# A change to a kernel

A Trainium2 kernel in raw Bass. Each change is traced through the code before it is run; then its result is given, and at the end why.

## The inputs

From the reference program:

~~~python
D_MODEL = 1024
BATCH = 1
SEQ = 256
DEPTH = 2
GDN_HEADS = 4
GDN_HEAD_DIM = 128
GDN_WIDTH = GDN_HEADS * GDN_HEAD_DIM
GDN_CONV = 4
GDN_CHUNK = 64
RWKV_HEADS = 8
RWKV_HEAD_DIM = 64
RWKV_WIDTH = RWKV_HEADS * RWKV_HEAD_DIM
RWKV_W_LORA = 64
RWKV_A_LORA = 64
RWKV_G_LORA = 128
RWKV_IN = 3 * RWKV_WIDTH + RWKV_W_LORA + RWKV_A_LORA + RWKV_G_LORA
SB_HEADS = 8
SB_HEAD_DIM = 64
SB_WIDTH = SB_HEADS * SB_HEAD_DIM
SB_BLOCK = 128
N_BRANCH = 3
IN_SPLITS = (3 * GDN_WIDTH, GDN_WIDTH, GDN_HEADS, GDN_HEADS, RWKV_IN, 3 * SB_WIDTH, N_BRANCH * D_MODEL)
D_IN = 3 * GDN_WIDTH + GDN_WIDTH + 2 * GDN_HEADS + RWKV_IN + 3 * SB_WIDTH + N_BRANCH * D_MODEL
D_FF_DENSE = 2816
N_EXPERTS = 8
TOP_K = 2
D_FF_EXPERT = 3584
N_DENSE_LAYERS = (DEPTH + 1) // 2
N_MOE_LAYERS = DEPTH // 2
RMS_EPS = 1e-6
GN_EPS = 64e-5
L2_EPS = 1e-6
kernel_name = "hybrid_gdn_rwkv7_stickbreak_moe"
~~~

The reference program's inputs, by name, type and shape:

~~~text
x: float32 [1, 256, 1024]
norm_mix_g: float32 [2, 1024]
w_in: float32 [2, 1024, 8456]
gdn_conv_w: float32 [2, 4, 1536]
gdn_a_log: float32 [2, 4]
gdn_dt_bias: float32 [2, 4]
gdn_norm_g: float32 [2, 128]
rwkv_mu: float32 [2, 1792]
rwkv_w0: float32 [2, 512]
rwkv_w2: float32 [2, 64, 512]
rwkv_a0: float32 [2, 512]
rwkv_a2: float32 [2, 64, 512]
rwkv_g2: float32 [2, 128, 512]
rwkv_k_k: float32 [2, 512]
rwkv_k_a: float32 [2, 512]
rwkv_r_k: float32 [2, 8, 64]
rwkv_ln_g: float32 [2, 512]
rwkv_ln_b: float32 [2, 512]
w_branch_gdn: float32 [2, 512, 1024]
w_branch_rwkv: float32 [2, 512, 1024]
w_branch_sb: float32 [2, 512, 1024]
w_out: float32 [2, 1024, 1024]
norm_ffn_g: float32 [2, 1024]
ffn_w_gate: float32 [1, 1024, 2816]
ffn_w_up: float32 [1, 1024, 2816]
ffn_w_down: float32 [1, 2816, 1024]
router_w: float32 [1, 1024, 8]
moe_w_gate: float32 [1, 8, 1024, 3584]
moe_w_up: float32 [1, 8, 1024, 3584]
moe_w_down: float32 [1, 8, 3584, 1024]
final_norm_g: float32 [1024]
~~~

## The kernel

This version passes the check below. Parts that the changes do not touch are left out, as marked.

~~~python
import math
from contextlib import ExitStack
import concourse.bass as bass
from concourse import mybir
F32 = mybir.dt.float32
I32 = mybir.dt.int32
ALU = mybir.AluOpType
ACT = mybir.ActivationFunctionType
AX_X = mybir.AxisListType.X
P = 128
D = 1024
KD = D // P
T = 256
NT = T // P
C = 64
NCH = T // C
DEPTH = 2
GH = 4
RP = 4
GW = 512
O_Z, O_BA, O_RW, O_SB, O_GATE = 1536, 2048, 2056, 3848, 5384
RW_TILES = 14
FFD, FFE, NE = 2816, 3584, 8
# ... lines 24 to 34 stand in the diff
    def __init__(self, handle, per_layer):
        self.handle, self.per_layer, self.given = handle, per_layer, 0
    def by(self, ins, n=1):
        self.given += n
        return ins.then_inc(self.handle, n)
    def wait(self, eng, layer, count):
        value = layer * self.per_layer + count
        if value > 0:
            eng.wait_ge(self.handle, value)
def build(nc, a, out):
    ctx = ExitStack()
    with ctx:
        def sb(name, shape, dt=F32):
            return ctx.enter_context(nc.sbuf_tensor(name, shape, dt))
        def sem(name):
            return ctx.enter_context(nc.semaphore(name))
        signals = []
        def sig(name, per_layer):
            s = Signal(sem(name), per_layer)
            signals.append((name, s))
            return s
        x = sb("x", [P, NT, D])
        hn = sb("hn", [P, NT, D])
        hnT = sb("hnT", [P, KD, T])
        oT = sb("oT", [P, 3, GH, T])
        ident = sb("ident", [P, P])
# ... lines 61 to 64 left out
        before = sb("before", [P, P])
# ... lines 66 to 73 left out
        slots_iota = sb("slots_iota", [P, CAP])
# ... lines 75 to 88 left out
        def region(floats, at=None):
            start = top[0] if at is None else at
            assert start + floats <= ring_floats + arena_floats, (start, floats, ring_floats + arena_floats)
            top[0] = max(top[0], start + floats) if at is None else top[0]
            return pool[:, start:start + floats]
        def slot(n):
            return pool[:, n * SLOT:(n + 1) * SLOT]
        banks = [ctx.enter_context(nc.psum_tensor(f"bank{i}", [P, 512], F32)) for i in range(8)]
        proj, B = banks[:2], banks[2:]
        stage = region(2 * 2 * 260).rearrange("p (b t n) -> p b t n", b=2, t=2)
        X = region(1024).rearrange("p (i n) -> p i n", i=8)
# ... lines 100 to 103 left out
        qkv = region(12 * T).rearrange("p (j t) -> p j t", j=12)
        zT = region(GH * T).rearrange("p (h t) -> p h t", h=GH)
        kb = region(1024).rearrange("p (t h n) -> p t h n", t=NT, h=GH)
        kdec = region(1024).rearrange("p (t h n) -> p t h n", t=NT, h=GH)
        vb = region(1024).rearrange("p (t h n) -> p t h n", t=NT, h=GH)
        qdec = region(1024).rearrange("p (t h n) -> p t h n", t=NT, h=GH)
        EE = region(2048).rearrange("p (t k h n) -> p t k h n", t=NT, k=2, h=GH)
        U = region(1024).rearrange("p (t h n) -> p t h n", t=NT, h=GH)
        wT = region(1024).rearrange("p (t h n) -> p t h n", t=NT, h=GH)
        VN = region(1024).rearrange("p (t h n) -> p t h n", t=NT, h=GH)
# ... lines 114 to 120 stand in the diff
        hl = region(RW_TILES * T).rearrange("p (j t) -> p j t", j=RW_TILES)
        lw = region(1024).rearrange("p (t n) -> p t n", t=NT)
        aT = region(1024).rearrange("p (j t) -> p j t", j=RP)
# ... lines 124 to 130 stand in the diff
        g4_at = shared + RW_TILES * T + 4096 + 2048
        rsq = pool[:, g4_at:g4_at + 1024].rearrange("p (j t) -> p j t", j=RP)
        rtmp = pool[:, g4_at + 1024:g4_at + 2048].rearrange("p (j t) -> p j t", j=RP)
# ... lines 134 to 152 left out
        mT = region(KD * T).rearrange("p (j t) -> p j t", j=KD)
        gate = region(1024).rearrange("p (b n) -> p b n", b=2)
        mtmp = region(512)
        top[0] = MRING * SLOT
        ffT = region(22 * T).rearrange("p (j t) -> p j t", j=22)
# ... lines 158 to 164 stand in the diff
        selwT = region(T)
        ye = region(D)
        fgain = region(D)
        rt = region(NT * 16 * NE).rearrange("p (t k e) -> p t k e", t=NT, k=16)
        rs = region(64)
# ... lines 170 to 176 stand in the diff
        fgain_loaded = sem("fgain_loaded")
        consts_ready = sem("consts_ready")
        pool_step = sem("pool_step")
        vec_mm = sem("vec_mm")
        vec_ready = sem("vec_ready")
        slot_loaded = [sem(f"slot{i}_loaded") for i in range(MRING)]
        out_stored = sem("out_stored")
        dve_step = sem("dve_step")
        act_step = sem("act_step")
        loads = []
        slot_count = [0] * MRING
        slot_last = [None] * MRING
        turn = [0]
        def add_load(src, view, ring=RING):
            s = turn[0] % ring
            turn[0] = s + 1
            slot_count[s] += 1
            loads.append((src, view, s, slot_count[s], slot_last[s]))
            slot_last[s] = len(loads) - 1
            return len(loads) - 1
        tiled = lambda w: w.rearrange("(k p) n -> p k n", p=P)
        L = []
        for l in range(DEPTH):
# ... lines 200 to 225 stand in the diff
            k, m = loads[n][1]
            return slot(loads[n][2])[:, 0:k * m].rearrange("p (k n) -> p k n", k=k)
        xnorm_ready = sig("xnorm_ready", 4)
        hnT_mm = sig("hnT_mm", 8)
        hnT_ready = sig("hnT_ready", 8)
        proj_mm = sig("proj_mm", 45)
        raw_ready = sig("raw_ready", 13)
        raw_used = sig("raw_used", 13)
        zt_ready = sig("zt_ready", 2)
# ... lines 235 to 321 left out
        qk_ready = sig("qk_ready", 4)
        oc_ready = sig("oc_ready", 4)
        sv_ready = sig("sv_ready", 2)
        gate_ready = sig("gate_ready", 12)
        merge_step = sig("merge_step", 12)
        xo_mm = sig("xo_mm", 4)
        xo_ready = sig("xo_ready", 4)
# ... lines 329 to 335 stand in the diff
        oneh_ready = sem("oneh_ready")
        rank_mm = sem("rank_mm")
        passes_ready = sem("passes_ready")
        sel_ready = sem("sel_ready")
        gather_mm = sem("gather_mm")
        xg_ready = sem("xg_ready")
        selT_mm = sem("selT_mm")
# ... lines 343 to 348 stand in the diff
        fin_ready = sem("fin_ready")
        frms_ready = sem("frms_ready")
        margin_ready = sem("margin_ready")
        seld = sem("sel_parts_ready")
        all_added = sem("all_added")
        marg_exp = sem("marg_exp")
        def over(ap, n):
            return ap.unsqueeze(2).to_broadcast([ap.shape[0], ap.shape[1], n])
# ... lines 357 to 359 left out
        hid_base = DEPTH * proj_mm.per_layer
        down_base = down_mm.per_layer
# ... lines 362 to 443 left out
        def _(pe):
            mm = pe.matmul
            def arrived(n):
                pe.wait_ge(slot_loaded[loads[n][2]], 16 * loads[n][3])
            def release(n, signal):
                freed[n] = (signal.handle, signal.given)
            readers = []
            def proj_bank(l, reader, count):
                n = len(readers)
                readers.append((reader, l, count))
                if n >= 2:
                    signal, ll, c = readers[n - 2]
                    signal.wait(pe, ll, c)
                return proj[n % 2]
            def proj_tiles(l, n, reader, count):
                arrived(n)
                w = weights(n)
                tiles = loads[n][1][1] // P
                for j in range(0, tiles, 2):
                    ps = proj_bank(l, reader, count + j // 2 + 1)
                    for s in range(2):
                        for k in range(KD):
                            ins = mm(ps[:, s * T:(s + 1) * T], w[:, k, (j + s) * P:(j + s + 1) * P], hnT[:, k, :],
                                     start=(k == 0), stop=(k == KD - 1))
                    proj_mm.by(ins)
                release(n, proj_mm)
# ... lines 470 to 478 left out
            def solver(l, run):
# ... lines 480 to 484 left out
                for b in range(1, 6):
# ... lines 486 to 496 left out
                    for g in range(2):
# ... lines 498 to 503 left out
                            ins = mm(B[4 + g][:, i * P:(i + 1) * P], Y[:, 4 * g + i, :], XT[:, 4 * g + i, :],
                                     start=True, stop=True)
# ... lines 506 to 512 stand in the diff
                    for k in range(KD):
                        ins = mm(B[4][:, 8 * t:8 * t + 8], hnT[:, k, t * P:(t + 1) * P], weights(n)[:, k, :],
# ... lines 515 to 521 stand in the diff
                        mm(B[5][:, 16 + 8 * t + j:17 + 8 * t + j], square[:, j, t * P:(t + 1) * P], ones[:, 0:1],
                           start=True, stop=True)
# ... lines 524 to 573 left out
                for c in range(NCH):
# ... lines 575 to 580 left out
                    for h in range(GH):
                        mm(B[t][rows, h * P:(h + 1) * P], qdec[:, t, h, rows], S[:, h, :], start=(h == 0), stop=False,
                           skip_group_check=True)
# ... lines 584 to 588 left out
                    if c % 2:
                        for h in range(GH):
                            ins = mm(B[t][:, h * P:(h + 1) * P], EE[:, t, 1, h, :], VN[:, t, h, :], start=False,
                                     stop=(h == GH - 1), skip_group_check=True)
                        o_mm.by(ins)
                for t in range(NT):
                    on_ready.wait(pe, l, t + 1)
                    for h in range(GH):
                        ins = pe.transpose(B[2 + t][:, h * P:(h + 1) * P], on[:, t, h, :], ident[:])
# ... lines 598 to 604 stand in the diff
                    u_mm.by(mm(B[t][:, :], hl[0:64, 12, t * P:(t + 1) * P], lora[0:64, l, :], start=True, stop=True))
                for q in range(2):
# ... lines 607 to 620 left out
                for q in range(2):
# ... lines 622 to 628 left out
                    for t in range(NT):
                        for k in range(2):
                            bank = (B[4], B[5], B[0], B[1])[2 * t + k]
# ... lines 632 to 641 left out
                    for t in range(NT):
                        for j in range(2):
                            for e in range(2):
# ... lines 645 to 649 left out
                                bank = B[2 + i % 2]
# ... lines 651 to 676 left out
                    for c in range(NCH):
# ... lines 678 to 689 left out
                        for j in range(2 if c < NCH - 1 else 0):
                            cs = slice(j * P, (j + 1) * P)
# ... lines 692 to 695 left out
                        if c % 2:
                            for j in range(2):
                                for e in range(2):
                                    i = 4 * t + 2 * j + e
                                    cs = slice(j * P + 64 * e, j * P + 64 * e + 64)
                                    mm(ybank[:, cs], G4[:, i, 3, :], TK[:, t, 3, cs], start=False, stop=False,
                                       skip_group_check=True)
# ... lines 703 to 714 left out
                for t in range(NT):
                    for j in range(RP):
# ... lines 717 to 733 stand in the diff
                def scores(h):
                    j, e = h // 2, h % 2
                    rows = slice(64 * e, 64 * e + 64)
                    bank = B[h % 4]
                    if h >= 4:
                        att_raw.wait(pe, l, h - 3)
                    mm(bank[:, 0:T], qkT[rows, 4 + j, 0:P], qkT[rows, j, :], start=True, stop=False,
                       skip_group_check=True)
                    z_scores.by(mm(bank[:, T:T + P], qkT[rows, 4 + j, P:T], qkT[rows, j, P:T], start=False, stop=False,
                                   skip_group_check=True))
                def sums(h):
                    bank = B[h % 4]
                    sp_ready.wait(pe, l, h + 1)
                    mm(bank[:, 0:384], neg_suffix[:], sp[:, h % 2, :], start=False, stop=False, skip_group_check=True)
                    loga_mm.by(mm(bank[:, P:T], neg_ones[:], sp[:, h % 2, T:T + P], start=False, stop=True,
                                  skip_group_check=True))
                def values(h):
                    j, e = h // 2, h % 2
                    bank = B[4 + j % 2]
# ... lines 753 to 755 left out
                    rows = slice(64 * e, 64 * e + 64)
                    cs = slice(64 * h, 64 * h + 64)
                    mm(bank[rows, 0:T], sv[:, 0, cs], att[:, h % 2, 0:T], start=True, stop=False, skip_group_check=True)
                    ins = mm(bank[rows, P:T], sv[:, 1, cs], att[:, h % 2, T:T + P], start=False, stop=True,
                             skip_group_check=True)
                    pv_mm.by(ins)
                scores(0)
                for h in range(8):
                    if h < 7:
                        scores(h + 1)
# ... lines 766 to 801 stand in the diff
                    arrived(n)
                    for t in range(NT):
                        for half in range(2):
                            ins = mm(B[2 * t + half][:, :], ffT[:, f, t * P:(t + 1) * P],
                                     weights(n)[:, i, half * 512:half * 512 + 512], start=(f == 0),
                                     stop=(f == FFD // P - 1))
                    if i == loads[n][1][0] - 1:
                        down_mm.by(ins)
                        release(n, down_mm)
                former = None
                for c, (g, u, d) in enumerate(L[l]["ffn"]):
                    arrived(g)
# ... lines 814 to 820 stand in the diff
                            for k in range(KD):
                                ins = mm(proj[f % 2][:, s * T:(s + 1) * T], w[:, k, i * P:(i + 1) * P], hnT[:, k, :],
                                         start=(k == 0), stop=(k == KD - 1))
                        ff_mm.by(ins)
                        if former:
                            down_tile(*former)
                        former = (f, d, i)
                    release(g, ff_mm)
                    release(u, ff_mm)
                down_tile(*former)
            def routing():
                for t in range(NT):
                    for k in range(KD):
                        ins = mm(B[4][:, NE * t:NE * t + NE], hnT[:, k, t * P:(t + 1) * P], router_w[:, k, :],
                                 start=(k == 0), stop=(k == KD - 1))
# ... lines 836 to 838 left out
                mm(B[5][:, 0:NE], before[:], oh[0], start=True, stop=True)
                mm(B[5][:, NE:2 * NE], before[:], oh[1], start=True, stop=False)
# ... lines 841 to 899 stand in the diff
                ins = pe.transpose(B[5][:, P * l:P * l + V_ROWS], vec_rows[0:V_ROWS, l, :], ident[0:V_ROWS, 0:V_ROWS])
            ins.then_inc(vec_mm, 1)
            for l in range(DEPTH):
                transposes_of_hn(l, 0)
                hnT_ready.wait(pe, l, 4)
                if l == 0:
                    pe.wait_ge(vec_ready, 1)
                    pe.wait_ge(par_loaded, 16 * (6 * DEPTH + 1))
# ... lines 908 to 920 left out
        def _(act):
# ... lines 922 to 939 left out
            def stage_raw(l, first, n, i0):
                for i in range(n):
                    proj_mm.wait(act, l, first + i + 1)
# ... lines 943 to 957 left out
            def deltanet(l):
# ... lines 959 to 962 left out
                for i in range(2):
                    proj_mm.wait(act, l, 6 + i + 1)
# ... lines 965 to 1062 left out
            def attention(l):
                ob_ready.wait(act, l, 2)
                for i in range(4):
                    proj_mm.wait(act, l, 15 + i + 1)
                    qk_ready.by(A(qkT[:, 2 * i:2 * i + 2, :], proj_view(l, 15 + i), ACT.Copy,
                                  scale=0.125 if i < 2 else 1.0))
                for t in range(NT):
                    proj_mm.wait(act, l, 19 + t + 1)
# ... lines 1071 to 1090 left out
            def merge(l):
                for m in range(12):
                    proj_mm.wait(act, l, 21 + 2 * m + 1)
                    if m >= 2:
                        merge_step.wait(act, l, m - 1)
# ... lines 1096 to 1103 left out
            act.wait_ge(par_loaded, 16 * (6 * DEPTH + 1))
            for l in range(DEPTH):
# ... lines 1106 to 1111 left out
                merge(l)
                rms(l, 1)
                if l == 0:
                    dense_ffn(l)
            act.wait_ge(margin_ready, 1)
            A(rs[:, 8:10], rs[:, 4:6], ACT.Exp).then_inc(marg_exp, 1)
# ... lines 1118 to 1128 stand in the diff
            link(ins)
            link(A(stat[:, 34:36], stat[:, 32:34], ACT.Ln, scale=1.0 / D, bias=eps_c[:, 0:1]))
            A(stat[:, 36:38], stat[:, 34:36], ACT.Exp, scale=-0.5).then_inc(frms_ready, 1)
        @block.vector
        def _(v):
# ... lines 1134 to 1138 left out
            tt, ts, stt = v.tensor_tensor, v.tensor_scalar, v.scalar_tensor_tensor
            heads = lambda bank: bank.rearrange("p (h n) -> p h n", h=4)
            def vec(l, row, n=1):
                return vecs[:, l, row:row + n]
# ... lines 1143 to 1164 left out
            def deltanet(l):
                link(v.memset(stage[:, :, :, 0:4], 0.0))
                for i in range(6):
                    raw_ready.wait(v, l, i + 1)
                    for tap in range(4):
                        for s in range(2):
                            j = 2 * i + s
                            src = stage[:, i % 2, s, 1 + tap:1 + tap + T]
# ... lines 1173 to 1251 left out
                for t in range(NT):
                    onT_mm.wait(v, l, t + 1)
                    zt_ready.wait(v, l, 2)
                    oa_ready.by(stt(oT[:, 0, :, t * P:(t + 1) * P], heads(B[2 + t][:, :]), vec(l, V_GNG),
                                    zT[:, :, t * P:(t + 1) * P], ALU.mult, ALU.mult))
            def rwkv(l):
                for i in range(7):
                    raw_ready.wait(v, l, 6 + i + 1)
# ... lines 1260 to 1353 left out
            def merge(l):
                for m in range(12):
                    jj = (m % 4) * 2
                    gate_ready.wait(v, l, m + 1)
                    proj_mm.wait(v, l, 22 + 2 * m + 1)
                    bank = proj[(l * proj_mm.per_layer + 22 + 2 * m) % 2][:, :].rearrange("p (s t) -> p s t", s=2)
# ... lines 1360 to 1366 left out
                for half in range(2):
                    for t in range(NT):
                        xo_mm.wait(v, l, 2 * half + t + 1)
                        cs = slice(512 * half, 512 * half + 512)
                        xo_ready.by(tt(x[:, t, cs], x[:, t, cs], B[2 * half + t][:, :], ALU.add))
            def dense_ffn(l):
# ... lines 1373 to 1375 left out
                down_mm.wait(v, 0, down_mm.per_layer)
                for t in range(NT):
                    for half in range(2):
                        cs = slice(512 * half, 512 * half + 512)
# ... lines 1380 to 1382 left out
            def routing():
# ... lines 1384 to 1413 left out
                for t in range(NT):
                    link(stt(rt[:, t, 10, :], rt[:, 0, 8, :], float(CAP), B[5][:, NE * t:NE * t + NE], ALU.mult, ALU.add))
# ... lines 1416 to 1418 left out
                for i in range(MAX_PASSES):
                    link(ts(rt[0:1, 0, 11, :], rt[0:1, 0, 7, :], float(i) + 0.5, None, ALU.is_le))
                    link(v.tensor_reduce(table[0:1, i + 1:i + 2], rt[0:1, 0, 11, :], AX_X, ALU.add))
                link(v.tensor_copy(table[0:1, 0:1], rt[0:1, 0, 7, NE - 1:NE]))
# ... lines 1423 to 1464 stand in the diff
            v.wait_ge(consts_ready, 1)
            v.wait_ge(par_loaded, 16 * (6 * DEPTH + 1))
            for l in range(DEPTH):
# ... lines 1468 to 1471 left out
                merge(l)
# ... lines 1473 to 1477 left out
            v.memset(rs[:, 60:61], 0.0).then_inc(all_added, 1)
            v.wait_ge(frms_ready, 1)
            v.wait_ge(fgain_loaded, 16)
            for t in range(NT):
                stt(x[:, t, :], x[:, t, :], stat[:, 36 + t:37 + t], fgain, ALU.mult, ALU.mult).then_inc(fin_ready, 1)
        @block.sync
        def _(sp_):
            for t in range(NT):
                sp_.dma_start(x[:, t, :], a["x"][0, t * P:(t + 1) * P, :]).then_inc(x_loaded, 16)
# ... lines 1487 to 1496 left out
            def load(n):
                src, _, s, _, former = loads[n]
                if former is not None:
                    sp_.wait_ge(*freed[former])
                if n == L[0]["ffn_first"]:
                    xo_ready.wait(sp_, 0, 4)
                sp_.dma_start(weights(n), src).then_inc(slot_loaded[s], 16)
            for n in range(RING):
                load(n)
            for l in range(DEPTH):
                sp_.dma_start(lora[0:64, l, :], a["rwkv_w2"][l]).then_inc(par_loaded, 16)
                sp_.dma_start(lora[64:128, l, :], a["rwkv_a2"][l]).then_inc(par_loaded, 16)
                sp_.dma_start(g2[:, l, :], a["rwkv_g2"][l]).then_inc(par_loaded, 16)
                sp_.dma_start(w0[:, l, :], a["rwkv_w0"][l].partition_broadcast(P)).then_inc(par_loaded, 16)
                sp_.dma_start(head_scalars[:, l, 0, :], a["gdn_a_log"][l].partition_broadcast(P)).then_inc(par_loaded, 16)
                sp_.dma_start(head_scalars[:, l, 1, :], a["gdn_dt_bias"][l].partition_broadcast(P)).then_inc(par_loaded, 16)
            sp_.dma_start(router_w[:], a["router_w"][0].rearrange("(k p) n -> p k n", p=P)).then_inc(par_loaded, 16)
            for n in range(RING, n_loads):
                load(n)
            for n in slot_last:
                sp_.wait_ge(*freed[n])
            xo_ready.wait(sp_, DEPTH - 1, 4)
            sp_.dma_start(fgain, a["final_norm_g"].partition_broadcast(P)).then_inc(fgain_loaded, 16)
            sp_.wait_ge(passes_ready, 1)
# ... lines 1521 to 1541 stand in the diff
            sp_.dma_start(out[0, 0:P, :], x[:, 0, :]).then_inc(out_stored, 16)
            sp_.wait_ge(fin_ready, 2)
# ... lines 1544 to 1550 stand in the diff
        'router_w', 'moe_w_gate', 'moe_w_up', 'moe_w_down', 'final_norm_g']
def kernel(**inputs):
# ... lines 1553 to 1566 left out
~~~

## The check

Each version is built for the chip and then run in the instruction-level simulator with its race detector on. The run must end, and the outputs must be finite and agree with the reference within bounds. A version can fail by a data race, a semaphore race, a deadlock, NaN or inf, wrong values, a read of memory that it has not written, or a refusal by the build. The simulator fills memory that was never written with NaN and refuses most reads of bytes that still belong to an earlier tile.

## Change 1, to the kernel above

~~~diff
--- before.py
+++ after.py
@@ -24,11 +24,13 @@
 RMS_EPS, L2_EPS, GN_EPS = 1e-6, 1e-6, 64e-5
 W_FACTOR = 0.6065306597126334
 NEG = -1e30
-CAP = 96
+CAP = 80
 MAX_PASSES = 2 * T // CAP + NE
-SLOT = 4096
-RING = 3
-MRING = 7
+SLOT = 2048
+RING = 6
+MRING = 14
+FT = FFE // P
+SW = 256
 V_NMG, V_NFG, V_CONV, V_MU, V_A0, V_KK, V_KA, V_RK, V_LNG, V_LNB, V_GNG = 0, 8, 16, 64, 78, 82, 86, 90, 94, 98, 102
 V_ROWS = 103
 class Signal:
@@ -114,7 +116,6 @@
         S = region(512).rearrange("p (h n) -> p h n", h=GH)
         on = region(1024).rearrange("p (t h n) -> p t h n", t=NT, h=GH)
         gdn_top = top[0]
-        square = X
         square = pool[:, ring_floats + 1040:ring_floats + 1040 + 2048].rearrange("p (j t) -> p j t", j=8)
         diag = pool[:, ring_floats + 1040 + 2048:ring_floats + 1040 + 4096].rearrange("p (t k h n) -> p t k h n", t=NT, k=2, h=GH)
         top[0] = shared
@@ -124,7 +125,6 @@
         bonus = region(1024).rearrange("p (j t) -> p j t", j=RP)
         kkT = region(1024).rearrange("p (j t) -> p j t", j=RP)
         TK = region(2048).rearrange("p (t k n) -> p t k n", t=NT, k=4)
-        E = TK
         E = pool[:, shared + RW_TILES * T + 4096:shared + RW_TILES * T + 4096 + 1536].rearrange(
             "p (t j k n) -> p t j k n", t=NT, j=2, k=3)
         G4 = region(4096).rearrange("p (i k n) -> p i k n", i=8, k=4)
@@ -158,7 +158,8 @@
         sg = region(512).rearrange("p (b n) -> p b n", b=2)
         top[0] = MRING * SLOT
         xgT = region(KD * CAP).rearrange("p (k n) -> p k n", k=KD)
-        heT = region(28 * CAP).rearrange("p (j n) -> p j n", j=28)
+        heT = region(FT * CAP).rearrange("p (j n) -> p j n", j=FT)
+        yT = region(KD * CAP).rearrange("p (j n) -> p j n", j=KD)
         sge = region(2 * CAP).rearrange("p (b n) -> p b n", b=2)
         sel = region(NT * CAP).rearrange("p (t n) -> p t n", t=NT)
         selw = region(NT * CAP).rearrange("p (t n) -> p t n", t=NT)
@@ -170,7 +171,6 @@
         table = region(32)
         selb = region(NT * CAP).rearrange("p (t n) -> p t n", t=NT)
         pass_expert = sb("pass_expert", [1, 32], I32)
-        assert MRING * SLOT >= 0
         vec_loaded = sem("vec_loaded")
         par_loaded = sem("par_loaded")
         x_loaded = sem("x_loaded")
@@ -200,26 +200,26 @@
             it = {}
             def cols(lo, n, w=tiled(a["w_in"][l])):
                 return add_load(w[:, :, lo:lo + n], (KD, n))
-            it["qkv"] = [cols(512 * i, 512) for i in range(3)]
+            it["qkv"] = [cols(SW * i, SW) for i in range(6)]
             it["ba"] = cols(O_BA, 8)
-            it["z"] = cols(O_Z, 512)
-            it["rw"] = [cols(O_RW + 512 * i, 512) for i in range(3)] + [cols(O_RW + 1536, 256)]
-            it["sb"] = [cols(O_SB + 512 * i, 512) for i in range(3)]
+            it["z"] = [cols(O_Z + SW * i, SW) for i in range(2)]
+            it["rw"] = [cols(O_RW + SW * i, SW) for i in range(7)]
+            it["sb"] = [cols(O_SB + SW * i, SW) for i in range(6)]
             it["merge"] = []
             for b, name in enumerate(("w_branch_gdn", "w_branch_rwkv", "w_branch_sb")):
-                it["merge"].append([(cols(O_GATE + b * D + 512 * i, 512),
-                                     add_load(tiled(a[name][l])[:, :, 512 * i:512 * i + 512], (4, 512)))
-                                    for i in range(2)])
-            it["out"] = [add_load(tiled(a["w_out"][l])[:, :, 512 * i:512 * i + 512], (KD, 512)) for i in range(2)]
+                for i in range(2):
+                    lo = O_GATE + b * D + 512 * i
+                    it["merge"].append((cols(lo, SW), add_load(tiled(a[name][l])[:, :, 512 * i:512 * i + 512], (4, 512)),
+                                        cols(lo + SW, SW)))
+            it["out"] = [add_load(tiled(a["w_out"][l])[:, :, SW * i:SW * i + SW], (KD, SW)) for i in range(4)]
             if l == 0:
                 it["ffn_first"] = len(loads)
                 it["ffn"] = []
-                for f in range(0, FFD, 512):
-                    n = min(512, FFD - f)
+                for f in range(0, FFD, SW):
                     it["ffn"].append((
-                        add_load(tiled(a["ffn_w_gate"][0])[:, :, f:f + n], (KD, n), MRING),
-                        add_load(tiled(a["ffn_w_up"][0])[:, :, f:f + n], (KD, n), MRING),
-                        add_load(tiled(a["ffn_w_down"][0][f:f + n, :]), (n // P, D), MRING)))
+                        add_load(tiled(a["ffn_w_gate"][0])[:, :, f:f + SW], (KD, SW), MRING),
+                        add_load(tiled(a["ffn_w_up"][0])[:, :, f:f + SW], (KD, SW), MRING),
+                        add_load(tiled(a["ffn_w_down"][0][f:f + SW, :]), (SW // P, D), MRING)))
             L.append(it)
         n_loads = len(loads)
         def weights(n):
@@ -329,7 +329,7 @@
         ff_mm = sig("ff_mm", 22)
         ff_silu = sig("ff_silu", 22)
         ff_ready = sig("ff_ready", 22)
-        down_mm = sig("down_mm", 6)
+        down_mm = sig("down_mm", 11)
         fx_ready = sig("fx_ready", 1)
         once = [ff_mm, ff_silu, ff_ready, down_mm, fx_ready]
         logit_mm = sem("logit_mm")
@@ -343,6 +343,8 @@
         selT_ready = sem("selT_ready")
         he_silu = sem("he_silu")
         he_ready = sem("he_ready")
+        yT_ready = sem("yT_ready")
+        y_tok_mm = sem("y_tok_mm")
         ye_ready = sem("ye_ready")
         sc_mm = sem("sc_mm")
         sc_added = sem("sc_added")
@@ -506,7 +508,7 @@
                         x_mm.by(ins)
             def deltanet(l):
                 for i, n in enumerate(L[l]["qkv"]):
-                    proj_tiles(l, n, raw_ready, 2 * i)
+                    proj_tiles(l, n, raw_ready, i)
                 n = L[l]["ba"]
                 arrived(n)
                 for t in range(NT):
@@ -515,7 +517,8 @@
                                  start=(k == 0), stop=(k == KD - 1))
                 ba_mm.by(ins)
                 release(n, ba_mm)
-                proj_tiles(l, L[l]["z"], zt_ready, 0)
+                for i, n in enumerate(L[l]["z"]):
+                    proj_tiles(l, n, zt_ready, i)
                 square_ready.wait(pe, l, 1)
                 for t in range(NT):
                     for j in range(8):
@@ -598,7 +601,7 @@
                     onT_mm.by(ins)
             def rwkv(l):
                 for i, n in enumerate(L[l]["rw"]):
-                    proj_tiles(l, n, raw_ready, 6 + 2 * i)
+                    proj_tiles(l, n, raw_ready, 6 + i)
                 lora_in.wait(pe, l, 1)
                 oa_ready.wait(pe, l, 2)
                 for t in range(NT):
@@ -717,17 +720,18 @@
                         ins = pe.transpose(B[1 + t][:, j * P:(j + 1) * P], y_tok[:, t, j * P:(j + 1) * P], ident[:])
                     ynT_mm.by(ins)
             def attention(l):
-                for i, n in enumerate(L[l]["sb"][:2]):
-                    proj_tiles(l, n, qk_ready, 2 * i)
-                n = L[l]["sb"][2]
-                arrived(n)
+                for i, n in enumerate(L[l]["sb"][:4]):
+                    proj_tiles(l, n, qk_ready, i)
                 for t in range(NT):
                     ps = proj_bank(l, sv_ready, t + 1)
-                    for k in range(KD):
-                        ins = mm(ps[:, :], hnT[:, k, t * P:(t + 1) * P], weights(n)[:, k, :], start=(k == 0),
-                                 stop=(k == KD - 1))
+                    for half, n in enumerate(L[l]["sb"][4:]):
+                        arrived(n)
+                        for k in range(KD):
+                            ins = mm(ps[:, half * SW:(half + 1) * SW], hnT[:, k, t * P:(t + 1) * P], weights(n)[:, k, :],
+                                     start=(k == 0), stop=(k == KD - 1))
                     proj_mm.by(ins)
-                release(n, proj_mm)
+                for n in L[l]["sb"][4:]:
+                    release(n, proj_mm)
                 ob_ready.wait(pe, l, 2)
                 qk_ready.wait(pe, l, 4)
                 sv_ready.wait(pe, l, 2)
@@ -766,36 +770,35 @@
                     sums(h)
                     values(h)
             def merge(l):
-                for b in range(3):
-                    for half in range(2):
-                        ng, nb = L[l]["merge"][b][half]
-                        arrived(ng)
-                        arrived(nb)
-                        for j in range(0, 4, 2):
-                            m = 4 * b + 2 * half + j // 2 + 1
-                            for w, src, kt, reader in ((weights(ng), hnT, KD, gate_ready),
-                                                       (weights(nb), oT[:, b], GH, merge_step)):
-                                ps = proj_bank(l, reader, m)
-                                for s in range(2):
-                                    for k in range(kt):
-                                        ins = mm(ps[:, s * T:(s + 1) * T], w[:, k, (j + s) * P:(j + s + 1) * P],
-                                                 src[:, k, :], start=(k == 0), stop=(k == kt - 1))
-                                proj_mm.by(ins)
-                        release(ng, proj_mm)
-                        release(nb, proj_mm)
+                for i, (g0, nb, g1) in enumerate(L[l]["merge"]):
+                    for jp, ng in enumerate((g0, g1)):
+                        m = 2 * i + jp + 1
+                        for n, j0, src, kt, reader in ((ng, 0, hnT, KD, gate_ready),
+                                                       (nb, 2 * jp, oT[:, i // 2], GH, merge_step)):
+                            arrived(n)
+                            ps = proj_bank(l, reader, m)
+                            for s in range(2):
+                                for k in range(kt):
+                                    ins = mm(ps[:, s * T:(s + 1) * T], weights(n)[:, k, (j0 + s) * P:(j0 + s + 1) * P],
+                                             src[:, k, :], start=(k == 0), stop=(k == kt - 1))
+                            proj_mm.by(ins)
+                            if n == ng or jp == 1:
+                                release(n, proj_mm)
                 for half in range(2):
-                    n = L[l]["out"][half]
-                    arrived(n)
                     for t in range(NT):
                         if half == 0 and t == 0:
                             merge_step.wait(pe, l, 12)
                             oc_ready.wait(pe, l, 4)
                         bank = B[2 * half + t]
-                        for k in range(KD):
-                            ins = mm(bank[:, :], mT[:, k, t * P:(t + 1) * P], weights(n)[:, k, :], start=(k == 0),
-                                     stop=(k == KD - 1))
+                        for s in range(2):
+                            n = L[l]["out"][2 * half + s]
+                            arrived(n)
+                            for k in range(KD):
+                                ins = mm(bank[:, s * SW:(s + 1) * SW], mT[:, k, t * P:(t + 1) * P], weights(n)[:, k, :],
+                                         start=(k == 0), stop=(k == KD - 1))
                         xo_mm.by(ins)
-                    release(n, xo_mm)
+                    for s in range(2):
+                        release(L[l]["out"][2 * half + s], xo_mm)
             def dense_ffn(l):
                 def down_tile(f, n, i):
                     ff_ready.wait(pe, 0, f + 1)
@@ -814,7 +817,7 @@
                     arrived(u)
                     tiles = loads[g][1][1] // P
                     for i in range(tiles):
-                        f = 4 * c + i
+                        f = 2 * c + i
                         if f >= 2:
                             ff_ready.wait(pe, 0, f - 1)
                         for s, w in ((0, weights(g)), (1, weights(u))):
@@ -841,59 +844,70 @@
                 mm(B[5][:, NE:2 * NE], ones[:], oh[0], start=False, stop=True)
                 mm(B[5][:, 2 * NE:3 * NE], ones[:], oh[0], start=True, stop=False)
                 mm(B[5][:, 2 * NE:3 * NE], ones[:], oh[1], start=False, stop=True).then_inc(rank_mm, 1)
+            def gather(i):
+                pe.wait_ge(sel_ready, i + 1)
+                pe.wait_ge(sc_added, i * 4 + 4)
+                for k in range(KD):
+                    cs = slice((k % 4) * CAP, (k % 4 + 1) * CAP)
+                    mm(B[k // 4][:, cs], hn[:, 0, k * P:(k + 1) * P], sel[:, 0, :], start=True, stop=False)
+                    ins = mm(B[k // 4][:, cs], hn[:, 1, k * P:(k + 1) * P], sel[:, 1, :], start=False, stop=True)
+                    if k % 4 == 3:
+                        ins.then_inc(gather_mm, 1)
             def experts():
                 pe.wait_ge(passes_ready, 1)
                 n_pass = pe.value_load(pass_expert[0:1, 0:1], min_val=1, max_val=MAX_PASSES)
+                gather(0)
                 with pe.Fori(0, n_pass) as i:
-                    pe.wait_ge(sel_ready, i + 1)
-                    for k in range(KD):
-                        bank = B[k // 4]
-                        cs = slice((k % 4) * CAP, (k % 4 + 1) * CAP)
-                        mm(bank[:, cs], hn[:, 0, k * P:(k + 1) * P], sel[:, 0, :], start=True, stop=False)
-                        ins = mm(bank[:, cs], hn[:, 1, k * P:(k + 1) * P], sel[:, 1, :], start=False, stop=True)
-                        if k % 4 == 3:
-                            ins.then_inc(gather_mm, 1)
-                    for t in range(NT):
-                        ins = pe.transpose(B[2][0:CAP, t * P:(t + 1) * P], selw[:, t, :], ident[:])
-                    ins.then_inc(selT_mm, 1)
-                    pe.wait_ge(xg_ready, i * 2 + 2)
+                    def arrived_load(k):
+                        pe.wait_ge(slot_loaded[k % MRING], i * 48 + 16 * (slot_count[k % MRING] + k // MRING + 1))
                     def down_tile(f):
-                        pe.wait_ge(he_ready, i * 28 + (f + 1))
-                        n = 3 * (f // 4) + 2
-                        if f % 4 == 0:
-                            pe.wait_ge(slot_loaded[n % MRING], i * 48 + 16 * (slot_count[n % MRING] + n // MRING + 1))
-                        w = slot(n % MRING).rearrange("p (k n) -> p k n", k=4)
-                        for half in range(2):
-                            ins = mm(B[4 + half][0:CAP, :], heT[:, f, :], w[:, f % 4, half * 512:half * 512 + 512],
-                                     start=(f == 0), stop=(f == 27), skip_group_check=True)
-                        if f % 4 == 3:
+                        pe.wait_ge(he_ready, i * FT + (f + 1))
+                        n = 3 * (f // 2) + 2
+                        if f % 2 == 0:
+                            arrived_load(n)
+                        w = slot(n % MRING).rearrange("p (k n) -> p k n", k=2)
+                        for j in range(KD):
+                            ins = mm(B[4 + j // 4][:, (j % 4) * CAP:(j % 4 + 1) * CAP], w[:, f % 2, j * P:(j + 1) * P],
+                                     heT[:, f, :], start=(f == 0 and j % 4 == 0), stop=(f == FT - 1 and j % 4 == 3),
+                                     skip_group_check=True)
+                        if f % 2:
                             ins.then_inc(down_mm.handle, 1)
-                    for f in range(28):
-                        if f % 4 == 0:
-                            for s in range(2):
-                                n = 3 * (f // 4) + s
-                                pe.wait_ge(slot_loaded[n % MRING],
-                                           i * 48 + 16 * (slot_count[n % MRING] + n // MRING + 1))
-                        ps = proj[f % 2]
-                        if f >= 2:
-                            pe.wait_ge(he_ready, i * 28 + (f - 1))
+                    for f in range(FT):
+                        if f % 2 == 0:
+                            arrived_load(3 * (f // 2))
+                            arrived_load(3 * (f // 2) + 1)
+                        if f == 0:
+                            pe.wait_ge(xg_ready, i * 2 + 2)
+                        else:
+                            pe.wait_ge(he_ready, i * FT + (f - 1))
                         for s in range(2):
-                            w = slot((3 * (f // 4) + s) % MRING).rearrange("p (k n) -> p k n", k=KD)
+                            w = slot((3 * (f // 2) + s) % MRING).rearrange("p (k n) -> p k n", k=KD)
                             for k in range(KD):
-                                ins = mm(ps[:, s * CAP:(s + 1) * CAP], w[:, k, (f % 4) * P:(f % 4 + 1) * P],
+                                ins = mm(proj[f % 2][:, s * CAP:(s + 1) * CAP], w[:, k, (f % 2) * P:(f % 2 + 1) * P],
                                          xgT[:, k, :], start=(k == 0), stop=(k == KD - 1))
                         ins.then_inc(proj_mm.handle, 1)
                         if f:
                             down_tile(f - 1)
-                    down_tile(27)
-                    pe.wait_ge(ye_ready, i * 2 + 2)
+                        if f == 8:
+                            pe.wait_ge(sc_added, i * 4 + 4)
+                            for t in range(NT):
+                                ins = pe.transpose(B[2][0:CAP, t * P:(t + 1) * P], selw[:, t, :], ident[:])
+                            ins.then_inc(selT_mm, 1)
+                    down_tile(FT - 1)
                     pe.wait_ge(selT_ready, i + 1)
-                    for t in range(NT):
-                        for half in range(2):
-                            ins = mm(B[2 * t + half][:, :], selwT[0:CAP, t * P:(t + 1) * P],
+                    gather(i + 1)
+                    for half in range(2):
+                        pe.wait_ge(yT_ready, i * 2 + (half + 1))
+                        for j in range(4):
+                            ins = pe.transpose(B[2 + half][0:CAP, j * P:(j + 1) * P], yT[:, 4 * half + j, :], ident[:])
+                        ins.then_inc(y_tok_mm, 1)
+                    for half in range(2):
+                        pe.wait_ge(ye_ready, i * 2 + (half + 1))
+                        pe.wait_ge(xg_ready, i * 2 + 4)
+                        for t in range(NT):
+                            ins = mm(B[half + 2 * t][:, :], selwT[0:CAP, t * P:(t + 1) * P],
                                      ye[0:CAP, half * 512:half * 512 + 512], start=True, stop=True)
                             ins.then_inc(sc_mm, 1)
-                    pe.wait_ge(sc_added, i * 4 + 4)
             pe.wait_ge(consts_ready, 1)
             pe.wait_ge(vec_loaded, 16 * 11 * DEPTH)
             for l in range(DEPTH):
@@ -1118,11 +1132,18 @@
             act.wait_ge(passes_ready, 1)
             n_pass = act.value_load(pass_expert[0:1, 0:1], min_val=1, max_val=MAX_PASSES)
             with act.Fori(0, n_pass) as i:
-                for f in range(28):
-                    act.wait_ge(proj_mm.handle, i * 28 + (hid_base + f + 1))
+                for f in range(FT):
+                    act.wait_ge(proj_mm.handle, i * FT + (hid_base + f + 1))
                     if f >= 2:
-                        act.wait_ge(he_ready, i * 28 + (f - 1))
+                        act.wait_ge(he_ready, i * FT + (f - 1))
                     A(sge[:, f % 2, :], proj[f % 2][:, 0:CAP], ACT.Silu).then_inc(he_silu, 1)
+                act.wait_ge(down_mm.handle, i * (FT // 2) + (down_base + FT // 2))
+                for half in range(2):
+                    A(yT[:, 4 * half:4 * half + 4, :], B[4 + half][:, 0:4 * CAP].rearrange("p (k n) -> p k n", k=4),
+                      ACT.Copy).then_inc(yT_ready, 1)
+                for half in range(2):
+                    act.wait_ge(y_tok_mm, i * 2 + (half + 1))
+                    A(ye[0:CAP, half * 512:half * 512 + 512], B[2 + half][0:CAP, :], ACT.Copy).then_inc(ye_ready, 1)
             act.wait_ge(all_added, 1)
             for t in range(NT):
                 ins = A(hn[:, t, :], x[:, t, :], ACT.Square, accum_out=stat[:, 32 + t:33 + t])
@@ -1423,42 +1444,47 @@
                 link(ts(table[0:1, 1:MAX_PASSES + 1], table[0:1, 1:MAX_PASSES + 1], float(NE - 1), None, ALU.min))
                 v.tensor_copy(pass_expert[0:1, 0:MAX_PASSES + 1], table[0:1, 0:MAX_PASSES + 1]).then_inc(passes_ready, 1)
                 v.wait_ge(passes_ready, 1)
+            def places(i):
+                for t in range(NT):
+                    p1, p2 = rs[:, 16 + t:17 + t], rs[:, 18 + t:19 + t]
+                    w1, w2 = rs[:, 12 + t:13 + t], rs[:, 14 + t:15 + t]
+                    ts(sel[:, t, :], slots_iota[:], p1, None, ALU.is_equal)
+                    ts(selw[:, t, :], slots_iota[:], p1, w1, ALU.is_equal, ALU.mult)
+                    ts(selb[:, t, :], slots_iota[:], p2, w2, ALU.is_equal, ALU.mult).then_inc(seld, 1)
+                    v.wait_ge(seld, i * 4 + (2 * t + 1))
+                    stt(sel[:, t, :], slots_iota[:], p2, sel[:, t, :], ALU.is_equal, ALU.add)
+                    ins = tt(selw[:, t, :], selw[:, t, :], selb[:, t, :], ALU.add)
+                    if t == 0:
+                        ins.then_inc(seld, 1)
+                ins.then_inc(sel_ready, 1)
+                v.wait_ge(sel_ready, i + 1)
+                ts(rs[:, 16:20], rs[:, 16:20], -float(CAP), None, ALU.add).then_inc(seld, 1)
+                v.wait_ge(seld, i * 4 + 4)
+            def gathered(i):
+                for q in range(2):
+                    v.wait_ge(gather_mm, i * 2 + (q + 1))
+                    tt(xgT[:, 4 * q:4 * q + 4, :], B[q][:, 0:4 * CAP].rearrange("p (k n) -> p k n", k=4),
+                       over(vec(1, V_NFG + 4 * q, 4), CAP), ALU.mult).then_inc(xg_ready, 1)
             def experts():
                 n_pass = v.value_load(pass_expert[0:1, 0:1], min_val=1, max_val=MAX_PASSES)
+                v.memset(rs[:, 61:62], 0.0).then_inc(sc_added, 4)
+                places(0)
+                gathered(0)
                 with v.Fori(0, n_pass) as i:
-                    for t in range(NT):
-                        p1, p2 = rs[:, 16 + t:17 + t], rs[:, 18 + t:19 + t]
-                        w1, w2 = rs[:, 12 + t:13 + t], rs[:, 14 + t:15 + t]
-                        ts(sel[:, t, :], slots_iota[:], p1, None, ALU.is_equal)
-                        ts(selw[:, t, :], slots_iota[:], p1, w1, ALU.is_equal, ALU.mult)
-                        ts(selb[:, t, :], slots_iota[:], p2, w2, ALU.is_equal, ALU.mult).then_inc(seld, 1)
-                        v.wait_ge(seld, i * 4 + (2 * t + 1))
-                        stt(sel[:, t, :], slots_iota[:], p2, sel[:, t, :], ALU.is_equal, ALU.add)
-                        ins = tt(selw[:, t, :], selw[:, t, :], selb[:, t, :], ALU.add)
-                        if t == 0:
-                            ins.then_inc(seld, 1)
-                    ins.then_inc(sel_ready, 1)
-                    v.wait_ge(sel_ready, i + 1)
-                    ts(rs[:, 16:20], rs[:, 16:20], -float(CAP), None, ALU.add).then_inc(seld, 1)
-                    for q in range(2):
-                        v.wait_ge(gather_mm, i * 2 + (q + 1))
-                        tt(xgT[:, 4 * q:4 * q + 4, :], B[q][:, 0:4 * CAP].rearrange("p (k n) -> p k n", k=4),
-                           over(vec(1, V_NFG + 4 * q, 4), CAP), ALU.mult).then_inc(xg_ready, 1)
-                    v.wait_ge(selT_mm, i + 1)
-                    v.tensor_copy(selwT[0:CAP, :], B[2][0:CAP, 0:T]).then_inc(selT_ready, 1)
-                    for f in range(28):
-                        v.wait_ge(he_silu, i * 28 + (f + 1))
+                    for f in range(FT):
+                        v.wait_ge(he_silu, i * FT + (f + 1))
                         tt(heT[:, f, :], sge[:, f % 2, :], proj[f % 2][:, CAP:2 * CAP], ALU.mult).then_inc(he_ready, 1)
-                    v.wait_ge(down_mm.handle, i * 7 + (down_base + 7))
+                        if f == 9:
+                            v.wait_ge(selT_mm, i + 1)
+                            v.tensor_copy(selwT[0:CAP, :], B[2][0:CAP, 0:T]).then_inc(selT_ready, 1)
+                            places(i + 1)
+                    gathered(i + 1)
                     for half in range(2):
-                        v.tensor_copy(ye[0:CAP, half * 512:half * 512 + 512], B[4 + half][0:CAP, :]).then_inc(ye_ready, 1)
-                    for t in range(NT):
-                        for half in range(2):
-                            v.wait_ge(sc_mm, i * 4 + (2 * t + half + 1))
+                        for t in range(NT):
+                            v.wait_ge(sc_mm, i * 4 + (2 * half + t + 1))
                             cs = slice(half * 512, half * 512 + 512)
-                            tt(x[:, t, cs], x[:, t, cs], B[2 * t + half][:, :], ALU.add).then_inc(sc_added, 1)
-                    v.wait_ge(seld, i * 4 + 4)
-                    v.wait_ge(sc_added, i * 4 + 4)
+                            ins = tt(x[:, t, cs], x[:, t, cs], B[half + 2 * t][:, :], ALU.add)
+                            ins.then_inc(sc_added, 1)
             v.wait_ge(vec_mm, 1)
             v.tensor_copy(vecs[:, :, 0:V_ROWS], B[5][:, 0:2 * P].rearrange("p (l n) -> p l n", l=DEPTH)[:, :, 0:V_ROWS]
                           ).then_inc(vec_ready, 1)
@@ -1521,21 +1547,21 @@
             n_pass = sp_.value_load(pass_expert[0:1, 0:1], min_val=1, max_val=MAX_PASSES)
             with sp_.Fori(0, n_pass) as i:
                 e = sp_.value_load(pass_expert[0:1, bass.ds(i + 1, 1)], min_val=0, max_val=NE - 1)
-                for k in range(21):
+                for k in range(3 * FT // 2):
                     f, kind = k // 3, k % 3
                     pf, pk = divmod(k - MRING, 3)
                     if pk < 2:
-                        sp_.wait_ge(proj_mm.handle, i * 28 + (hid_base + 4 * pf + 4))
+                        sp_.wait_ge(proj_mm.handle, i * FT + (hid_base + 2 * pf + 2))
                     else:
-                        sp_.wait_ge(down_mm.handle, i * 7 + (down_base + pf + 1))
+                        sp_.wait_ge(down_mm.handle, i * (FT // 2) + (down_base + pf + 1))
                     if kind < 2:
                         w = a["moe_w_gate"] if kind == 0 else a["moe_w_up"]
-                        src = w[0, bass.ds(e, 1), :, 512 * f:512 * f + 512].rearrange("a (k p) n -> p (a k) n", p=P)
-                        k_, m_ = KD, 512
+                        src = w[0, bass.ds(e, 1), :, SW * f:SW * f + SW].rearrange("a (k p) n -> p (a k) n", p=P)
+                        k_ = KD
                     else:
-                        src = a["moe_w_down"][0, bass.ds(e, 1), 512 * f:512 * f + 512, :].rearrange(
+                        src = a["moe_w_down"][0, bass.ds(e, 1), SW * f:SW * f + SW, :].rearrange(
                             "a (k p) n -> p (a k) n", p=P)
-                        k_, m_ = 4, D
+                        k_ = SW // P
                     sp_.dma_start(slot(k % MRING).rearrange("p (k n) -> p k n", k=k_), src).then_inc(
                         slot_loaded[k % MRING], 16)
             sp_.wait_ge(fin_ready, 1)
@@ -1544,7 +1570,7 @@
             sp_.dma_start(out[0, P:T, :], x[:, 1, :]).then_inc(out_stored, 16)
             sp_.wait_ge(out_stored, 32)
         for name, s in signals:
-            if not (s.given == s.per_layer * (1 if s in once else DEPTH)): print(name, s.given, s.per_layer)
+            assert s.given == s.per_layer * (1 if s in once else DEPTH), (name, s.given, s.per_layer)
 _INS = ['x', 'norm_mix_g', 'w_in', 'gdn_conv_w', 'gdn_a_log', 'gdn_dt_bias', 'gdn_norm_g', 'rwkv_mu', 'rwkv_w0',
         'rwkv_w2', 'rwkv_a0', 'rwkv_a2', 'rwkv_g2', 'rwkv_k_k', 'rwkv_k_a', 'rwkv_r_k', 'rwkv_ln_g', 'rwkv_ln_b',
         'w_branch_gdn', 'w_branch_rwkv', 'w_branch_sb', 'w_out', 'norm_ffn_g', 'ffn_w_gate', 'ffn_w_up', 'ffn_w_down',
~~~

### Trace

1. Hunks in order.
 - Constants: CAP 96 to 80, so MAX_PASSES is 14; SLOT 2048, RING 6, MRING 14; new FT = 28, SW = 256.
 - Two dead bindings (`square = X`, `E = TK`) and an assert go.
 - Regions: xgT, heT shrink; yT is new.
 - Loads are cut into 256-column pieces: qkv 6, z 2, rw 7, sb 6, merge triples, out 4, ffn 11 chunks.
 - `down_mm` becomes 11; new semaphores yT_ready, y_tok_mm.
 - PE: deltanet, rwkv, attention, merge, dense_ffn indices; `gather(i)` lifted out; experts rewritten on B[0..5], proj.
 - ACT: yT and ye copies.
 - Vector: `places`, `gathered`, pipelined experts, `sc_added` pre-incremented by 4.
 - SP: 42 expert loads per pass. The final count print becomes an assert.

2. Space. RING*SLOT is 12288 floats and MRING*SLOT 28672, both as before. Expert regions: xgT 768 to 640, heT 2688 to 2240, yT +640, which is +64; sge drops 32 and sel, selw, selb drop 32 each. The sum shrinks, so no space question remains.

3. Does every piece fit a slot? `cols(..., SW)` is 8*256 = 2048; branch weights are 4*512 = 2048; ffn down is 2*1024 = 2048. These fill exactly one slot; `ba`, with 8 columns, takes 8*8 = 64. RWKV covers 7*256 = 1792 columns = 14 tiles, matching RW_TILES.

4. Do the asserted counts hold? proj_mm per layer: 6 + 2 + 7 + 4 + 2 + 24 = 45, the declared value. Each `proj_tiles` call now has two tiles, so j = 0 only and the reader count is `count + 1`: raw_ready 1..6, then 7..13; zt_ready 1, 2; qk_ready 1..4. down_mm: `i == loads[n][1][0] - 1` with k = 2 gives one increment per chunk, 11. xo_mm stays 4. The assert passes on these.

5. Can the ring of 6 stall PE? Merge takes g0, nb, g1, nb: three consecutive slots, g0 released after its gate product, g1 after its own, nb after jp == 1. SP meets them as g0, nb, g1, and none needs a later load first. sv holds two slots together, out holds two per half. Six slots suffice. Layer 0 has 44 mixer loads, so the ffn starts at slot 2; its first load waits `xo_ready.wait(sp_, 0, 4)`, which guards the slots above the ring. The 33 ffn loads touch all 14 slots, so `slot_last` has no None.

6. Expert loads. k runs 0..41, three uses per slot, 48 per pass, as in `i * 48 + 16 * (slot_count[...] + k // MRING + 1)`. For k = 0, `divmod(-14, 3)` is (-5, 1), so the wait is i*28 + 90 - 8. The previous occupant is load 28, f = 9, kind 1, tiles 18 and 19, needing (i-1)*28 + 90 + 20: the same number. For k = 14: (0, 0), tiles 0 and 1, count 2. For k = 41: (9, 0), count 20. The down form uses 14 per pass and base 11 and matches likewise.

7. Down projection in transposed form. Output is B[4 + j//4], columns 80*(j%4), 128 partitions. Only f == 0 with j%4 == 0 starts; the Trainium skill's PSUM page says that such a matmul clears the written-bits of the whole bank on the quadrants written, and later matmuls without it overwrite where the bit is clear. So f = 0, j = 1..3 overwrite and f = 1..27 accumulate. No partial sum is lost. The operands are [128,128] and [128,80] from SBUF, written by SP and Vector, both waited for.

8. ACT's new copies: `act.wait_ge(down_mm.handle, i * (FT // 2) + (down_base + FT // 2))` is 25 in pass 0, reached by down_tile(27). yT is read by PE after yT_ready; ye is written after y_tok_mm and read after ye_ready. ScalarE may read PSUM and write SBUF. B[4], B[5] are restarted next pass only after PE has waited for both yT_ready counts.

9. Removed waits: Vector no longer waits on sc_added at the loop's end. Is the next read of x in the next pass ordered? PE waits on `sc_added, i * 4 + 4` at f == 8, then transposes and signals selT_mm, which Vector waits for at f == 9, long before its next addition. That path covers it.

10. Now sc_added by hand. Vector: `v.memset(rs[:, 61:62], 0.0).then_inc(sc_added, 4)` gives 4. `gather(0)` waits sel_ready 1 and `sc_added, i * 4 + 4` = 4: met. gather_mm reaches 2, Vector's gathered(0) brings xg_ready to 2. Pass 0: f = 0 starts; at f = 8 PE waits sc_added 4: met. Vector at f = 9 takes selT_mm 1, gives selT_ready 1 and runs places(1), so sel_ready is 2 and seld is 8.

11. End of pass 0. PE finishes down_tile(27), passes `selT_ready, i + 1`, and enters `gather(i + 1)`, that is gather(1). It waits sel_ready 2: met. Next it waits `pe.wait_ge(sc_added, i * 4 + 4)` with argument 1: 8. The value is 4. Who supplies the other four? Only the printed `ins.then_inc(sc_added, 1)` in Vector's last loop, four times, each after `v.wait_ge(sc_mm, i * 4 + (2 * half + t + 1))`.

12. sc_mm is incremented by PE's scatter matmuls, which stand after `gather(i + 1)` in PE's own stream. PE cannot reach them. Vector meanwhile stands earlier, in `gathered(i + 1)`, at `gather_mm` 3, which PE's blocked gather would give. Could ACT help? It finishes the yT copies and then waits y_tok_mm 1, also after the gather on PE. SP runs ahead and stops when its slot waits fail. So the cycle is PE on sc_added 8, Vector on gather_mm 3.

13. Does the pass count or data avoid it? `min_val=1` and 512 assignments over 80 slots make at least seven passes; even a single pass runs gather(1) unconditionally. No scheduling choice alters it. Lines 1473 to 1477 are not shown; the printed increments already account for the values that the waits use.

14. Weighing. Mixer and dense counts close, and places, slots and PSUM groups close. The gather of the next pass demands the additions of the current pass, which the same queue issues later. That is certain in the first pass on every schedule. A build refusal over the increment of 4 is a lesser possibility. The run is expected to stop in the first expert pass with PE and Vector waiting on each other.

Verdict before the run: it deadlocks (chance of passing: 3 in 100).

### Result

The version deadlocked.

~~~text
DeadlockException: Deadlock detected!
simulate(): machine quiescent with 42 timeline(s) still parked — deadlock:
  core 0 I-5507: parked on SemWait { wait: SyncWait { sync_type: semaphore, id: 246, ant_name: Some("sc_added"), wait_mode: sem_ge_reg, wait_value: None, wait_reg: Some("PE_tmp_5504") }, receive_overhead_ns: 29 }
  core 0 I-6679: parked on SemWait { wait: SyncWait { sync_type: semaphore, id: 243, ant_name: Some("y_tok_mm"), wait_mode: sem_ge_reg, wait_value: None, wait_reg: Some("Activation_tmp_6676") }, receive_overhead_ns: 8 }
[cut]
~~~

## Trying a fix

Steps 11 and 12 found it: I-5507 is PE's `sc_added` wait in `gather(1)`, asking for 8 against 4; I-6679 is ACT waiting on `y_tok_mm`, behind it. The message is cut after that. The wait at f == 8 already covers the earlier additions, so `gather` must drop its own.

~~~diff
--- before.py
+++ after.py
@@ -847,5 +847,4 @@
             def gather(i):
                 pe.wait_ge(sel_ready, i + 1)
-                pe.wait_ge(sc_added, i * 4 + 4)
                 for k in range(KD):
                     cs = slice((k % 4) * CAP, (k % 4 + 1) * CAP)
~~~

In pass i the wait at f == 8 counts the initial 4 and all 4*i earlier additions, so B[0] and B[1] are free for `gather(i + 1)`. `gather(0)` keeps `sel_ready`, which Vector signals after routing and the memset. Scatter still waits for `xg_ready` at 2i + 4. The remaining counts close on paper; a hidden race or wrong value in the pipelined tail, never yet run to its end, is the main risk. Chance of passing: 87 in 100.

The patched version passed the check.

The run confirms that with the wait gone the kernel ends and agrees with the reference; the patched version was not run on a chip. The patch cures the fault and gives up no overlap: the gather of the next pass still runs ahead of this pass's scatter. `gather(0)` no longer waits for the initial 4, which is first counted at `f == 8`. No other printed wait needs mending.

## Why change 1 failed

The rule comes from the code: one engine's stream cannot wait on what its own later instructions must enable. In the kernel before change 1, the wait for `sc_added` stood at the end of the pass, after that pass's own scatter matmuls, so its increments could arrive.

A chip would hang too (not run); the PE reordering in the Trainium skill moves only weight loads.

The trace in hindsight. The forecast was right. Steps 11 and 12 decided it, and they hold. Recounted numbers hold: 45 for `proj_mm`, 44 layer-0 mixer loads, 42 expert loads, 25 for ACT's first `down_mm` wait, at least seven passes. Step 14 is loose in one clause: the additions are issued by Vector, and what PE's own queue issues later is the scatter that enables them, as step 12 has it. Step 13 touched left-out lines, but the verdict did not need them. The doubt in step 14 about the increment of 4 is settled: the build accepted it, and the patched version keeps it.

To carry over. When a loop is pipelined so that the next pass's stage moves ahead of this pass's last stage, recompute every wait in the moved stage with its shifted argument, and check that no needed increment depends on instructions later on the same engine.
